# Starting the retention layer's first query/key projection before its RMS norm is finished, with the norm factor folded into the rotary tables, and a new order for the weight ring in that layer

A Trainium2 kernel in raw Bass, reviewed for correctness before it was run.

## The reference

~~~python
import jax, jax.numpy as jnp
from jax import lax
import numpy as np
D_MODEL = 1024
BATCH = 1
SEQ = 256
DEPTH = 2
DEC_BATCH = 8
DEC_SEQ = 4
PAST_LEN = 2048
PAGE_SIZE = 128
N_MIXERS = 2
N_CONV_LAYERS = (DEPTH + N_MIXERS - 1) // N_MIXERS
N_RET_LAYERS = DEPTH // N_MIXERS
CONV_DIM = D_MODEL
CONV_WIDTH = 3
RET_HEADS = 4
RET_DK = D_MODEL // RET_HEADS
RET_DV = 2 * RET_DK
RET_CHUNK = 128
ROPE_BASE = 10000.0
N_MEM = 256
XA_HEADS = 4
XA_DIM = D_MODEL // XA_HEADS
XA_WIDTH = XA_HEADS * XA_DIM
N_GROUPS = 4
EXPERTS_PER_GROUP = 8
N_EXPERTS = N_GROUPS * EXPERTS_PER_GROUP
TOP_K_IN_GROUP = 2
EXPERT_FF = 256
EPS = 1e-6
CONV_MIX_W = 3 * CONV_DIM
CONV_IN = CONV_MIX_W + XA_WIDTH
CONV_OUT_IN = CONV_DIM + XA_WIDTH
RET_MIX_W = 2 * RET_HEADS * RET_DK + 2 * RET_HEADS * RET_DV
RET_IN = RET_MIX_W + XA_WIDTH
RET_OUT_IN = RET_HEADS * RET_DV + XA_WIDTH
kernel_name = 'hybrid_conv_retention_hmoe_step'
def rmsnorm(x, g):
    xf = x.astype(jnp.float32)
    y = xf * lax.rsqrt(jnp.mean(xf * xf, axis=-1, keepdims=True) + EPS) * g.astype(jnp.float32)
    return y.astype(x.dtype)
def rotary(x, pos):
    half = x.shape[-1] // 2
    inv = ROPE_BASE ** (-jnp.arange(half, dtype=jnp.float32) / half)
    ang = pos.astype(jnp.float32)[:, None] * inv[None, :]
    cos = jnp.cos(ang)[None, :, None, :]
    sin = jnp.sin(ang)[None, :, None, :]
    x1, x2 = x[..., :half], x[..., half:]
    return jnp.concatenate([x1 * cos - x2 * sin, x1 * sin + x2 * cos], axis=-1)
def causal_conv(u, state, w):
    T = u.shape[1]
    full = jnp.concatenate([state.astype(u.dtype), u], axis=1)
    y = sum(w[k].astype(u.dtype) * full[:, k:k + T] for k in range(CONV_WIDTH))
    return y, full[:, T:]
def conv_mixer(z, state, w):
    b_gate = z[..., :CONV_DIM]
    c_gate = z[..., CONV_DIM:2 * CONV_DIM]
    v = z[..., 2 * CONV_DIM:3 * CONV_DIM]
    y, new_state = causal_conv(c_gate * v, state, w)
    return b_gate * y, new_state
def retention_scan(q, k, v, s0, log_g):
    B, T = q.shape[0], q.shape[1]
    L = RET_CHUNK if T % RET_CHUNK == 0 else T
    n = T // L
    idx = jnp.arange(L)
    diff = idx[:, None] - idx[None, :]
    decay = jnp.where(diff[None] >= 0,
                      jnp.exp(jnp.maximum(diff, 0)[None].astype(jnp.float32) * log_g[:, None, None]),
                      0.0)
    inner = jnp.exp((idx + 1).astype(jnp.float32)[:, None] * log_g[None, :])
    tail = jnp.exp((L - 1 - idx).astype(jnp.float32)[:, None] * log_g[None, :])
    full = jnp.exp(L * log_g)
    def to_chunks(a):
        return jnp.moveaxis(a.reshape((B, n, L) + a.shape[2:]), 1, 0)
    def step(s, qkv):
        qc, kc, vc = qkv
        scores = jnp.einsum('blhd,bmhd->bhlm', qc, kc) * decay[None]
        o_intra = jnp.einsum('bhlm,bmhe->blhe', scores, vc)
        o_cross = jnp.einsum('blhd,bhde->blhe', qc, s) * inner[None, :, :, None]
        s_new = full[None, :, None, None] * s + jnp.einsum(
            'blhd,blhe->bhde', kc * tail[None, :, :, None], vc)
        return s_new, o_intra + o_cross
    s_fin, o = lax.scan(step, s0, (to_chunks(q), to_chunks(k), to_chunks(v)))
    o = jnp.moveaxis(o, 0, 1).reshape(B, T, RET_HEADS, RET_DV)
    return o, s_fin
def retention_mixer(z, state, pos, gn_g):
    B, T = z.shape[0], z.shape[1]
    qd = RET_HEADS * RET_DK
    vd = RET_HEADS * RET_DV
    q = z[..., :qd].reshape(B, T, RET_HEADS, RET_DK).astype(jnp.float32)
    k = z[..., qd:2 * qd].reshape(B, T, RET_HEADS, RET_DK).astype(jnp.float32)
    v = z[..., 2 * qd:2 * qd + vd].reshape(B, T, RET_HEADS, RET_DV).astype(jnp.float32)
    g = z[..., 2 * qd + vd:2 * qd + 2 * vd].astype(jnp.float32)
    q = rotary(q, pos)
    k = rotary(k, pos) * (RET_DK ** -0.5)
    log_g = jnp.log1p(-jnp.exp2(-5.0 - jnp.arange(RET_HEADS, dtype=jnp.float32)))
    o, s_new = retention_scan(q, k, v, state.astype(jnp.float32), log_g)
    mu = jnp.mean(o, axis=-1, keepdims=True)
    var = jnp.mean(jnp.square(o - mu), axis=-1, keepdims=True)
    o = ((o - mu) * lax.rsqrt(var + EPS)).reshape(B, T, vd) * gn_g.astype(jnp.float32)
    return (jax.nn.silu(g) * o).astype(z.dtype), s_new
def cross_attn(q, mem_k, mem_v):
    B, T = q.shape[0], q.shape[1]
    s = jnp.einsum('bthd,bmhd->bhtm', q.astype(jnp.float32), mem_k.astype(jnp.float32)) * (XA_DIM ** -0.5)
    p = jax.nn.softmax(s, axis=-1)
    o = jnp.einsum('bhtm,bmhd->bthd', p, mem_v.astype(jnp.float32))
    return o.reshape(B, T, XA_WIDTH).astype(q.dtype)
def hier_moe(h, w_group, w_router, w_gate_up, w_down):
    def one_seq(hs):
        hf = hs.astype(jnp.float32)
        lg = hf @ w_group.astype(jnp.float32)
        pg = jax.nn.softmax(lg, axis=-1)
        g = jnp.argmax(lg, axis=-1)
        pg_sel = jnp.take_along_axis(pg, g[:, None], axis=1)[:, 0]
        le = (hf @ w_router.astype(jnp.float32)).reshape(-1, N_GROUPS, EXPERTS_PER_GROUP)
        sel = jnp.take_along_axis(le, g[:, None, None], axis=1)[:, 0]
        pe = jax.nn.softmax(sel, axis=-1)
        topv, topi = lax.top_k(pe, TOP_K_IN_GROUP)
        wts = topv / jnp.sum(topv, axis=-1, keepdims=True) * pg_sel[:, None]
        eidx = g[:, None] * EXPERTS_PER_GROUP + topi
        gate = jnp.sum(jax.nn.one_hot(eidx, N_EXPERTS, dtype=jnp.float32) * wts[..., None], axis=1)
        gu = jnp.einsum('td,edf->tef', hs, w_gate_up)
        act = jax.nn.silu(gu[..., :EXPERT_FF]) * gu[..., EXPERT_FF:] * gate[..., None].astype(hs.dtype)
        return jnp.einsum('tef,efd->td', act, w_down)
    return lax.map(one_seq, h)
def trunk(x, pos, conv_states, ret_states, mem_ks, mem_vs, norm_mix, norm_ffn, conv_w_in, conv_w,
          conv_w_out, ret_w_in, ret_gn, ret_w_out, moe_w_group, moe_w_router, moe_w_gate_up,
          moe_w_down, final_norm):
    B, T = x.shape[0], x.shape[1]
    new_conv, new_ret = [], []
    for i in range(DEPTH):
        h = rmsnorm(x, norm_mix[i])
        j = i // N_MIXERS
        if i % N_MIXERS == 0:
            z = h @ conv_w_in[j]
            mix, ns = conv_mixer(z[..., :CONV_MIX_W], conv_states[j], conv_w[j])
            new_conv.append(ns)
            q_x = z[..., CONV_MIX_W:]
            w_out = conv_w_out[j]
        else:
            z = h @ ret_w_in[j]
            mix, ns = retention_mixer(z[..., :RET_MIX_W], ret_states[j], pos, ret_gn[j])
            new_ret.append(ns)
            q_x = z[..., RET_MIX_W:]
            w_out = ret_w_out[j]
        xa = cross_attn(q_x.reshape(B, T, XA_HEADS, XA_DIM), mem_ks[i], mem_vs[i])
        x = x + jnp.concatenate([mix, xa], axis=-1) @ w_out
        x = x + hier_moe(rmsnorm(x, norm_ffn[i]), moe_w_group[i], moe_w_router[i],
                         moe_w_gate_up[i], moe_w_down[i])
    return rmsnorm(x, final_norm), jnp.stack(new_conv), jnp.stack(new_ret)
def setup_inputs(seed: int = 0) -> dict:
    key = jax.random.key(seed)
    ks = jax.random.split(key, 24)
    f32 = jnp.float32
    def nrm(k, shape, scale):
        return jax.random.normal(k, shape, f32) * scale
    return {
        'x_prompt': nrm(ks[0], (BATCH, SEQ, D_MODEL), 1.0),
        'x_sample': nrm(ks[1], (DEC_BATCH, DEC_SEQ, D_MODEL), 1.0),
        'state_conv': nrm(ks[2], (N_CONV_LAYERS, DEC_BATCH, CONV_WIDTH - 1, CONV_DIM), 1.0),
        'state_ret': nrm(ks[3], (N_RET_LAYERS, DEC_BATCH, RET_HEADS, RET_DK, RET_DV), 0.25),
        'cache_mem_k': nrm(ks[4], (DEPTH, DEC_BATCH, N_MEM, XA_HEADS, XA_DIM), 1.0),
        'cache_mem_v': nrm(ks[5], (DEPTH, DEC_BATCH, N_MEM, XA_HEADS, XA_DIM), 1.0),
        'mem_prompt': nrm(ks[6], (BATCH, N_MEM, D_MODEL), 1.0),
        'norm_mix': 1.0 + nrm(ks[7], (DEPTH, D_MODEL), 0.02),
        'norm_ffn': 1.0 + nrm(ks[8], (DEPTH, D_MODEL), 0.02),
        'mem_norm': 1.0 + nrm(ks[9], (DEPTH, D_MODEL), 0.02),
        'w_mem_kv': nrm(ks[10], (DEPTH, D_MODEL, 2 * XA_WIDTH), D_MODEL ** -0.5),
        'conv_w_in': nrm(ks[11], (N_CONV_LAYERS, D_MODEL, CONV_IN), D_MODEL ** -0.5),
        'conv_w': nrm(ks[12], (N_CONV_LAYERS, CONV_WIDTH, CONV_DIM), CONV_WIDTH ** -0.5),
        'conv_w_out': nrm(ks[13], (N_CONV_LAYERS, CONV_OUT_IN, D_MODEL), CONV_OUT_IN ** -0.5),
        'ret_w_in': nrm(ks[14], (N_RET_LAYERS, D_MODEL, RET_IN), D_MODEL ** -0.5),
        'ret_gn': 1.0 + nrm(ks[15], (N_RET_LAYERS, RET_HEADS * RET_DV), 0.02),
        'ret_w_out': nrm(ks[16], (N_RET_LAYERS, RET_OUT_IN, D_MODEL), RET_OUT_IN ** -0.5),
        'moe_w_group': nrm(ks[17], (DEPTH, D_MODEL, N_GROUPS), D_MODEL ** -0.5),
        'moe_w_router': nrm(ks[18], (DEPTH, D_MODEL, N_EXPERTS), D_MODEL ** -0.5),
        'moe_w_gate_up': nrm(ks[19], (DEPTH, N_EXPERTS, D_MODEL, 2 * EXPERT_FF), D_MODEL ** -0.5),
        'moe_w_down': nrm(ks[20], (DEPTH, N_EXPERTS, EXPERT_FF, D_MODEL), EXPERT_FF ** -0.5),
        'final_norm': 1.0 + nrm(ks[21], (D_MODEL,), 0.02),
    }
def reference(x_prompt, x_sample, state_conv, state_ret, cache_mem_k, cache_mem_v, mem_prompt,
              norm_mix, norm_ffn, mem_norm, w_mem_kv, conv_w_in, conv_w, conv_w_out, ret_w_in,
              ret_gn, ret_w_out, moe_w_group, moe_w_router, moe_w_gate_up, moe_w_down, final_norm):
    B = x_prompt.shape[0]
    mk, mv = [], []
    for i in range(DEPTH):
        kv = rmsnorm(mem_prompt, mem_norm[i]) @ w_mem_kv[i]
        mk.append(kv[..., :XA_WIDTH].reshape(B, N_MEM, XA_HEADS, XA_DIM))
        mv.append(kv[..., XA_WIDTH:].reshape(B, N_MEM, XA_HEADS, XA_DIM))
    mem_k_prompt = jnp.stack(mk)
    mem_v_prompt = jnp.stack(mv)
    pos_prompt = jnp.arange(SEQ, dtype=jnp.int32)
    pos_sample = PAST_LEN + jnp.arange(DEC_SEQ, dtype=jnp.int32)
    conv0 = [jnp.zeros((B, CONV_WIDTH - 1, CONV_DIM), x_prompt.dtype) for _ in range(N_CONV_LAYERS)]
    ret0 = [jnp.zeros((B, RET_HEADS, RET_DK, RET_DV), jnp.float32) for _ in range(N_RET_LAYERS)]
    y_prompt, conv_prompt, ret_prompt = trunk(
        x_prompt, pos_prompt, conv0, ret0,
        [mem_k_prompt[i] for i in range(DEPTH)], [mem_v_prompt[i] for i in range(DEPTH)],
        norm_mix, norm_ffn, conv_w_in, conv_w, conv_w_out, ret_w_in, ret_gn, ret_w_out,
        moe_w_group, moe_w_router, moe_w_gate_up, moe_w_down, final_norm)
    y_sample, conv_sample, ret_sample = trunk(
        x_sample, pos_sample,
        [state_conv[j] for j in range(N_CONV_LAYERS)], [state_ret[j] for j in range(N_RET_LAYERS)],
        [cache_mem_k[i] for i in range(DEPTH)], [cache_mem_v[i] for i in range(DEPTH)],
        norm_mix, norm_ffn, conv_w_in, conv_w, conv_w_out, ret_w_in, ret_gn, ret_w_out,
        moe_w_group, moe_w_router, moe_w_gate_up, moe_w_down, final_norm)
    return (y_prompt, y_sample, conv_prompt, conv_sample, ret_prompt, ret_sample, mem_k_prompt, mem_v_prompt)
_drawn_inputs = setup_inputs
def setup_inputs(seed=0):
    import zlib
    import numpy as np
    out = dict(_drawn_inputs(seed))
    spreads = {}
    factors = {'mem_norm': 2.768, 'ret_gn': 3.099, 'final_norm': 2.752}
    for name, (base, spread) in spreads.items():
        noise = np.random.default_rng([zlib.crc32(name.encode()), seed]).standard_normal(out[name].shape)
        drawn = base * np.exp(spread * noise) if base else spread * noise
        out[name] = __import__('jax').numpy.asarray(drawn.astype(out[name].dtype))
    for name, factor in factors.items():
        out[name] = (out[name] * factor).astype(out[name].dtype)
    return out
~~~

## The kernel before

This version passed the check below.

Parts that the change does not touch are left out, as marked.

~~~python
from contextlib import ExitStack
import numpy as np
import concourse.bass as bass
from concourse import mybir
F32 = mybir.dt.float32
I32 = mybir.dt.int32
U32 = mybir.dt.uint32
ALU = mybir.AluOpType
ACT = mybir.ActivationFunctionType
AX = mybir.AxisListType
P = 128
D = 1024
KD = D // P
TP, NB, NS = 256, 8, 4
TD = NB * NS
T = TP + TD
PAST = 2048
NM = 256
H = 4
DV = 512
FF = 256
NE, NG = 32, 4
EPG = NE // NG
EPS = 1e-6
SLOT = 4096
R = 7
SPILL = 6
CAP = 32
PASSES = -(-T // CAP)
PK = 4
PACKS = NE // PK
SPILL_PE = {"picked": 1, "turned": 2, "gate_up": 3, "gates_turned": 4, "act_turned": 5, "rows": 6}
SPILL_DVE = {"began": 1, "selected": 2, "gated": 3, "x_out": 5, "xt_out": 7, "gates_out": 8, "silu": 9, "act": 10,
             "actT_out": 11, "rows_out": 13, "added": 21}
STEP_PE, STEP_DVE = 14, 20
BIG = 3.0e38
BLK = [(0, 128), (128, 128), (256, 32)]
LOGG = [float(np.log1p(-np.exp2(-5.0 - h))) for h in range(H)]
SEQ_A = ([("kv0", c) for c in range(4)] + [("cin", c) for c in range(8)] + [("kc0", c) for c in range(4)]
         + [("vc0", c) for c in range(4)] + [("cout", c) for c in range(4)] + [("kv1", 0)])
MEMORY_IN = {1: 1, 3: 2, 5: 3}
def pack_sequence(l):
    out = []
    for i in range(PACKS):
        out += [("gu", (l, i, c)) for c in range(4)]
        if l == 0 and i in MEMORY_IN:
            out.append(("kv1", MEMORY_IN[i]))
        out += [("dn", (l, i, n)) for n in range(2)]
    return out
SEQ_B = ([x for h in range(H) for x in [("rin", 3 * h + c) for c in range(3)] + [("st", 2 * h + f) for f in range(2)]]
         + [("rin", 12), ("rin", 13)]
         + [("kc1", c) for c in range(4)] + [("vc1", c) for c in range(4)] + [("rout", c) for c in range(8)])
SEQ = SEQ_A + pack_sequence(0) + SEQ_B + pack_sequence(1)
EXTRA = {("gu", (0, 1, 1)): 0, ("gu", (1, 1, 1)): 1, ("gu", (1, 1, 2)): 2, ("gu", (1, 1, 3)): 3}
RING = [name for name in SEQ if name not in EXTRA]
AT = {name: n for n, name in enumerate(RING)}
SPILL_AT = {("dn", (l, PACKS - 1, 1)): l for l in range(2)}
def constant_columns():
    cols = [("ident", P), ("ones", P), ("tri", P), ("iota", NE), ("cos", T), ("sin", T),
            ("decay", H * 2 * P), ("dmask", TD), ("inner", H * NS), ("tail", 2 * H), ("kvm", 2 * H), ("fold", P),
            ("neghalf", 3), ("eps", 1), ("valid", 3), ("thr", PASSES - 1), ("slots", CAP)]
    at, out = 0, {}
    for n, w in cols:
        out[n] = (at, w)
        at += w
    return out, at
def parameter_columns():
    cols = [("mix0", 8), ("mix1", 8), ("ffn0", 8), ("ffn1", 8), ("mem0", 8), ("mem1", 8), ("final", 8),
            ("gn", 16), ("cw", 24)]
    at, out = 0, {}
    for n, w in cols:
        out[n] = (at, w)
        at += w
    return out, at
CC, NCC = constant_columns()
PC, NPC = parameter_columns()
def build(nc, a):
    with ExitStack() as ctx:
        def sb(name, words, dt=F32):
            return ctx.enter_context(nc.sbuf_tensor(name, [P, words], dt))
        sems = {}
        def S(name):
            if name not in sems:
                sems[name] = ctx.enter_context(nc.semaphore(name))
# ... lines 85 to 87 left out
        par = sb("par", NPC)
        xT_ = sb("xT", KD * T)
        hT_ = sb("hT", KD * T)
        small = sb("small", 96)
        arena = sb("arena", 20992)
        bank = [ctx.enter_context(nc.psum_tensor(f"bank{i}", [P, 512], F32)) for i in range(8)]
# ... lines 94 to 101 left out
        def v3(ap, k):
            return ap.rearrange("p (k t) -> p k t", k=k)
        HM1, KTO, VO, SQO, CATO, PHO, QMO = 0, 2048, 4096, 6144, 8448, 15360, 18688
        xT, hT = v3(xT_[:, :], KD), v3(hT_[:, :], KD)
        hm1 = v3(ar(HM1, KD * NM), KD)
        KT = v3(ar(KTO, 2048), 8)
        V = v3(ar(VO, 2048), 2)
        sq = v3(ar(SQO, KD * T), KD)
        cat = v3(ar(CATO, 24 * T), 24)
        memT = v3(ar(CATO, KD * NM), KD)
        hm0 = v3(ar(CATO + 2048, KD * NM), KD)
        qx = v3(ar(PHO, 8 * T), 8)
        qm_ = ar(QMO, 8 * T)
        qm = v3(qm_, 8)
        qm_diag = qm.rearrange("p h (b x) -> p h b x", x=TD + NS)[:, :, :, 0:NS]
        c_sb = [ar(SQO + 288 * i, T) for i in range(2)]
        full = [ar(SQO + 576 + 306 * i, 306) for i in range(2)]
        yc = [ar(SQO + 1188 + 288 * i, T) for i in range(2)]
        stc = v3(ar(PHO + 2304, 128), 8)
        cvp = v3(ar(PHO + 2432, 16), 8)
        cvs = v3(ar(PHO + 2448, 128), 8)
        Pm = [hT_[:, 256 * i:256 * i + 256] for i in range(2)]
        PT = [v3(hT_[:, 512 + 512 * i:1024 + 512 * i], 2) for i in range(2)]
        od = hT_[:, 1536:1792]
        mx, nb_, rs, rr = (small[:, 9 * i:9 * i + 9] for i in range(4))
        qTh, kTh = v3(ar(PHO, 576), 2), v3(ar(PHO + 576, 576), 2)
        vtok = v3(ar(PHO + 2304, 1024), 2)
        s1, on = v3(ar(HM1, 1024), 2), v3(ar(HM1 + 1024, 1024), 2)
        ktail, ST = v3(ar(SQO, 512), 2), ar(SQO + 512, 384)
        rot = ar(SQO + 896, 288)
        dec = CATO + 16 * T
        vdec, odec, ocr = ar(dec, 512), ar(dec + 512, 512), ar(dec + 1024, 512)
        kvar = [ar(dec + 1536 + 256 * i, 256) for i in range(2)]
        STd = ar(dec + 2048, TD)
        th = [ar(SQO + 1184 + 288 * i, T) for i in range(2)]
        bn6, mv, gv = small[:, 36:48], small[:, 48:52], small[:, 52:56]
        idle = small[0:1, 62:63]
        nrm = ar(PHO + 2752, 576)
        ms, rstd = nrm[:, 0:288], nrm[:, 288:576]
        ro = [PHO]
        def rt(n, dt=F32):
            x = ar(ro[0], n)
            ro[0] += n
            return x if dt == F32 else x.bitcast(dt)
        rlx = v3(rt(120), 3)
        rl = rlx[:, :, 0:NG + NE]
        lgp, gm8, em8, e8 = (v3(rt(24), 3) for _ in range(4))
        gi8, ei8 = (v3(rt(24, U32), 3) for _ in range(2))
        g4 = v3(rt(12), 3)
        gf, ng, ne, gs, es, fr = (rt(3) for _ in range(6))
        pen = v3(rt(12), 3)
        lem = rt(96).rearrange("p (b g e) -> p b g e", b=3, g=NG)
        ef, pe2, idxf = (v3(rt(6), 3) for _ in range(3))
        oh = rt(192).rearrange("p (b k e) -> p b k e", b=3, k=2)
        prod = rt(192).rearrange("p (b k e) -> p b k e", b=3, k=2)
        M, Gm = v3(rt(96), 3), v3(rt(96), 3)
# ... lines 158 to 162 left out
        ROUTE = 1728
        assert ro[0] <= PHO + ROUTE and PHO + ROUTE + 3072 <= 20992
        XGO = CATO + 2048 + SLOT
        htok_ = v3(ar(PHO + ROUTE, 3072), 3)
        htok = [htok_[:, b, :] for b in range(3)]
        yo, xg = ar(CATO, 1024), ar(CATO + 1024, 1024)
        onehot = ar(SQO, 3 * P).rearrange("p (b c s) -> p b c s", b=3, c=PK)
        gated = ar(SQO + 384, 3 * P).rearrange("p (b c s) -> p b c s", b=3, c=PK)
        onehot_m, gated_m = v3(ar(SQO, 3 * P), 3), v3(ar(SQO + 384, 3 * P), 3)
        act_, tg = ar(SQO + 768, FF), ar(SQO + 1024, FF)
        actT = v3(ar(SQO + 1280, FF), 2)
        GT = ar(SQO + (KD - 1) * T, T)
        xgT = v3(ar(XGO, 1024), KD)
# ... lines 176 to 182 left out
        def beside(name):
            half = SLOT // 2
            o = (CATO + 2048, KTO, CATO + 2048)
            kind = EXTRA[name]
            if kind == 3:
# ... lines 188 to 193 left out
        def rin_banks(c):
            return [bank[b][:, 0:T] for b in ((0, 1, 2, 3), None, (0, 1, 0, 1))[c % 3]] if c < 13 else \
                [bank[b][:, 0:T] for b in (4, 5, 4, 5)]
        counts = {}
        block = ctx.enter_context(nc.Block())
        NORM = {"mem": 0, "mix0": 1, "ffn0": 2, "mix1": 3, "ffn1": 4, "final": 5}
        COLLECTED = {"mix0": 0}
        SUMS = {"mem": 0, "mix0": 1, "mix1": 2, "final": 3}
        NORM_DONE = {"mem": 16, "mix0": 24, "mix1": 32, "final": 40}
        def wait_used(eng, name):
            k, c = name
            if k in ("gu", "dn"):
                l, i, part = c
                eng.wait_ge(S("gu_sum" if k == "gu" else "y_sum"), (4 if k == "gu" else 2) * (PACKS * l + i) + part + 1)
                return
            sem, v = {"kv0": ("kv_sum", 2 * (c + 1)), "kv1": ("kv_sum", 8 + 2 * (c + 1)),
                      "cin": ("cin_sum", 4 * (c + 1)), "rin": ("rin_sum", 4 * (c + 1)),
                      "kc0": ("dec_scores", c + 1), "kc1": ("dec_scores", 4 + c + 1),
                      "vc0": ("dec_pv", c + 1), "vc1": ("dec_pv", 4 + c + 1),
                      "cout": ("proj", 2 * (c + 1)), "rout": ("proj", 8 + c + 1),
                      "st": (f"state_stored{c % 2}", 16 * (c // 2 + 1))}[k]
            eng.wait_ge(S(sem), v)
        @block.sync
        def _(sp):
# ... lines 218 to 220 left out
            def source(name):
# ... lines 222 to 226 left out
                if k in ("gu", "dn"):
                    l, i, part = c
                    return a[k][((4 if k == "gu" else 2) * (PACKS * l + i)) + part]
                return a[k][c]
            def spill(L):
# ... lines 232 to 244 left out
            def load_beside(name):
# ... lines 246 to 258 left out
                for q in range(2):
                    sp.dma_start(dst[q], src[:, q * (SLOT // 2):(q + 1) * (SLOT // 2)]).then_inc(S(f"beside{kind}"), 16)
            for name in SEQ:
                if name in EXTRA:
# ... lines 263 to 267 left out
                src = source(name)
                sp.dma_start(slot(n % R)[:, 0:src.shape[1]], src).then_inc(S(f"landed{n % R}"), 16)
                if n == 0:
                    sp.dma_start(xT, a["xT"]).then_inc(S("x_in"), 16)
                if name in SPILL_AT:
                    spill(SPILL_AT[name])
        @block.tensor
        def _(pe):
            def norm_sum(name, n):
                if name in COLLECTED:
                    pe.wait_ge(S("squares_added"), COLLECTED[name] + 1)
# ... lines 279 to 282 left out
            KV_BANKS = ((0, 1, 2, 3, 4, 5, 6, 7), (3, 4, 4, 7, 4, 7, 4, 7))
            def memory_kv(i, j):
# ... lines 285 to 287 left out
                if c < 2:
                    for o in range(2):
                        f = (2 * mb + o) * P
                        for k in range(KD):
                            if i == 0 and j == 0 and o == 0:
                                pe.wait_ge(S("normed"), k + 1)
                            mm = pe.matmul(bank[KV_BANKS[i][j]][:, o * NM:(o + 1) * NM], w[:, k, f:f + P],
                                           src[:, k, :], start=(k == 0), stop=(k == KD - 1), skip_group_check=True)
# ... lines 296 to 402 left out
            def partial_sums(i):
                E = NG + NE
# ... lines 405 to 479 left out
            def turn_act():
                for f in range(2):
                    mm = pe.transpose(bank[3][:, f * P:(f + 1) * P], act_[:, f * P:(f + 1) * P], C("ident"))
                return mm
            def turn_picked(n, src):
                for k in range(4):
                    mm = pe.transpose(bank[n][:, k * P:(k + 1) * P], src[:, (4 * n + k) * P:(4 * n + k + 1) * P],
                                      C("ident"))
                return mm
            def spread(o):
                return pe.matmul(bank[2 + o % 3][:, 0:T], yo[:, o * P:(o + 1) * P], GT, start=True, stop=True)
            def experts(L):
# ... lines 492 to 513 left out
                for i in range(PACKS):
# ... lines 515 to 523 left out
                    if i + 1 < PACKS:
                        pick(i + 1)
                    if L == 0 and i == 0:
                        pe.wait_ge(S("kv1_out"), 2)
                    if L == 0 and i in MEMORY_IN:
                        j = 2 * MEMORY_IN[i]
                        memory_kv(1, j)
# ... lines 531 to 553 left out
                            picked(onehot_m, bank).then_inc(S(f"spill_pe{L}"), 1)
                            pe.wait_ge(S(f"spill_dve{L}"), it * STEP_DVE + SPILL_DVE["x_out"])
                            turn_picked(0, xg_x)
                            turn_picked(1, xg_x).then_inc(S(f"spill_pe{L}"), 1)
                            pe.wait_ge(S(f"spill_dve{L}"), it * STEP_DVE + SPILL_DVE["xt_out"])
                            for c in range(4):
                                pe.wait_ge(S(f"spill_landed{L}"), it * (16 * SPILL) + 16 * SPILL)
                                mm = gate_up_chunk(c, halves(slot(c)), xgT_x)
                            mm.then_inc(S(f"spill_pe{L}"), 1)
                            pe.wait_ge(S(f"spill_dve{L}"), it * STEP_DVE + SPILL_DVE["gated"])
                            turn_gates().then_inc(S(f"spill_pe{L}"), 1)
                            pe.wait_ge(S(f"spill_dve{L}"), it * STEP_DVE + SPILL_DVE["act"])
                            turn_act().then_inc(S(f"spill_pe{L}"), 1)
                            pe.wait_ge(S(f"spill_dve{L}"), it * STEP_DVE + SPILL_DVE["actT_out"])
                            for n in range(2):
                                mm = down_half(n, slot(4 + n))
                            mm.then_inc(S(f"spill_pe{L}"), 1)
                            pe.wait_ge(S(f"spill_dve{L}"), it * STEP_DVE + SPILL_DVE["gates_out"])
                            pe.wait_ge(S(f"spill_dve{L}"), it * STEP_DVE + SPILL_DVE["rows_out"])
                            for o in range(KD):
                                if o >= 3:
                                    pe.wait_ge(S(f"spill_dve{L}"), it * STEP_DVE + (SPILL_DVE["rows_out"] + o - 2))
                                spread(o).then_inc(S(f"spill_pe{L}"), 1)
                            pe.wait_ge(S(f"spill_dve{L}"), it * STEP_DVE + SPILL_DVE["added"])
            def project_in(name, c, src, drained, normed=None):
                outs = rin_banks(c) if name == "rin" else [bank[4 * (c % 2) + o][:, 0:T] for o in range(4)]
                w = landed(pe, (name, c)).rearrange("p (o k n) -> p o k n", o=4, k=KD)
                for o in range(4):
                    drained(c, o)
                    for k in range(KD):
                        if normed and o == 0:
                            pe.wait_ge(S("normed"), normed - KD + k + 1)
                        mm = pe.matmul(outs[o], w[:, o, k, :], src[:, k, :],
                                       start=(k == 0), stop=(k == KD - 1))
                    mm.then_inc(S(name + "_sum"), 1)
            pe.wait_ge(S("const_in"), 32)
            norm_sum("mem", NM)
            pe.wait_ge(S("ms_out"), 1)
            for j in range(4):
                memory_kv(0, j)
            norm_sum("mix0", T)
            for j in range(4, 8):
                if j == 7:
                    pe.wait_ge(S("ms_out"), 2)
                memory_kv(0, j)
            pe.wait_ge(S("kt_out"), 4)
            pe.wait_ge(S("v_out"), 4)
            pe.wait_ge(S("normed"), NORM_DONE["mix0"])
            def conv_drained(c, o):
                if c >= 2 and o == 0:
                    pe.wait_ge(S("conv_out"), c - 1)
                    pe.wait_ge(S("qx_out0"), c - 1)
            for c in range(8):
                project_in("cin", c, hT, conv_drained)
            pe.wait_ge(S("conv_out"), 8)
            pe.wait_ge(S("qx_out0"), 8)
            attention(0)
            project_out(0, 16)
            route(0)
            experts(0)
            pe.wait_ge(S("kv1_out"), 8)
            norm_sum("mix1", T)
            pe.wait_ge(S("ms_out"), 3)
            dec_t = slice(TP, T)
            def state_quad(h, n):
                half, dt = divmod(n, 2)
                pe.wait_ge(S("kvar_ready"), 2 * h + half + 1)
                pe.wait_ge(S("r_vdec"), h + 1)
                if n == 0 and h + 1 < H:
                    pe.wait_ge(S("roped"), h + 2)
                elif n == 0:
                    pe.wait_ge(S("qx_out1"), 1)
                for j in range(4):
                    if n:
                        pe.wait_ge(S("d_state"), 16 * h + 4 * (n - 1) + j + 1)
                    g = slice(32 * j, 32 * j + 32)
                    pe.matmul(bank[j][:, :], kvar[half][g, dt * P:(dt + 1) * P], vdec[g, :],
                              start=True, stop=True).then_inc(S("d_add"), 1)
            def query_drained(c, o):
                h = c // 3
                if h and o < 2:
                    pe.wait_ge(S("r_gg"), 4 * (h - 1) + 3 + o)
                elif h:
                    pe.wait_ge(S("r_s1out"), 2 * (h - 1) + o - 1)
                if h and o == 2:
                    fold_outputs(h - 1)
            def fold_outputs(h):
# ... lines 641 to 644 left out
            def values(h):
                w = v3(landed(pe, ("rin", 3 * h + 1)), KD)
                if h:
                    pe.wait_ge(S("d_odec"), h)
                for b in range(2):
                    if h and b:
                        pe.wait_ge(S("r_head"), h)
                    for k in range(KD):
                        mm = pe.matmul(bank[4 + b][:, :], hT[:, k, b * P:(b + 1) * P], w[:, k, :],
                                       start=(k == 0), stop=(k == KD - 1))
                        if k == KD - 1:
                            mm.then_inc(S("rin_sum"), 1)
                        if h and (b, k) in QUAD_AFTER:
                            state_quad(h - 1, QUAD_AFTER[(b, k)])
                for k in range(KD):
                    g = slice(32 * (k % 4), 32 * (k % 4) + 32)
                    mm = pe.matmul(bank[6][g, :], hT[:, k, dec_t], w[:, k, :], start=(k < 4), stop=(k >= 4),
                                   skip_group_check=True)
                mm.then_inc(S("rin_sum"), 2)
# ... lines 664 to 694 left out
            def gate_drained(c, o):
                h = c // 3
                if o < 2 and h:
                    pe.wait_ge(S("d_state"), 16 * (h - 1) + 13 + o)
                elif o >= 2:
# ... lines 700 to 715 left out
                for c in range(2):
                    mm = pe.matmul(bank[6][:, :], ST[:, (1 + c) * P:(2 + c) * P], vtok[:, c, :],
                                   start=(c == 0), stop=(c == 1))
                mm.then_inc(S("r_o"), 1)
            def cross_states(h):
                for f in range(2):
                    st = landed(pe, ("st", 2 * h + f)).rearrange("p (j d n) -> p j d n", j=4, d=2)
                    for dt in range(2):
                        for j in range(4):
                            b = 4 * f + j
                            pe.matmul(bank[7][32 * j:32 * j + 32, :], qm[:, 2 * h + dt, 32 * b:32 * b + 32],
                                      st[:, j, dt, :], start=(f == 0 and dt == 0), stop=(j > 0 and f == 1 and dt == 1),
                                      skip_group_check=True)
                pe.wait_ge(S("r_std"), h + 1)
                g = slice(32 * h, 32 * h + 32)
                pe.matmul(bank[7][0:TD, :], STd[g, :], vdec[g, :], start=False, stop=True,
                          skip_group_check=True).then_inc(S("d_cross"), 1)
            def turn_outputs(h):
                for c in range(2):
                    pe.wait_ge(S("r_normed"), 2 * h + c + 1)
                    for e in range(4):
                        mm = pe.transpose(bank[5 + c][:, e * P:(e + 1) * P], on[:, c, e * P:(e + 1) * P], C("ident"))
                    mm.then_inc(S("r_oturn"), 1)
            QUAD_AFTER = {(0, 7): 0, (1, 3): 1, (1, 7): 2}
            project_in("rin", 0, hT, query_drained, normed=NORM_DONE["mix1"])
            for h in range(H):
                values(h)
                keys_and_scores(h)
                project_in("rin", 3 * h + 2, hT, gate_drained)
                cross_states(h)
                turn_outputs(h)
                project_in("rin", 3 * h + 3, hT, query_drained)
            def last_drained(c, o):
                if o == 0:
                    pe.wait_ge(S("d_odec"), H)
                    state_quad(H - 1, 0)
                elif o == 1:
                    pe.wait_ge(S("r_head"), H)
                    state_quad(H - 1, 1)
                else:
                    if o == 2:
                        pe.wait_ge(S("r_normed"), 9)
                        for e in range(4):
                            mm = pe.transpose(bank[7][:, e * P:(e + 1) * P], on[:, 0, e * P:(e + 1) * P], C("ident"))
                        mm.then_inc(S("r_oturn"), 1)
                    pe.wait_ge(S("qx_out1"), o)
                    state_quad(H - 1, o)
            project_in("rin", 13, hT, last_drained)
            pe.wait_ge(S("qx_out1"), 5)
            pe.wait_ge(S("d_state"), 64)
# ... lines 766 to 769 left out
            experts(1)
            norm_sum("final", T)
        @block.scalar
        def _(act):
            def squares(name, src, n, ready):
                if SUMS[name]:
                    act.wait_ge(S("sumsq"), SUMS[name])
                act.activation(idle, C("eps")[0:1, :], ACT.Sqrt)
                for k in range(KD):
                    ready(k)
                    act.activation(sq[:, k, 0:n], src[:, k, :], ACT.Square).then_inc(S("squared"), 1)
                act.wait_ge(S("sumsq"), SUMS[name] + 1)
                if SUMS[name]:
                    act.wait_ge(S("normed"), NORM_DONE[name] - 8)
                act.activation(ms[:, 0:n], bank[7][:, 0:n], ACT.Sqrt, scale=1.0 / D, bias=C("eps")) \
                   .then_inc(S("ms_out"), 1)
            def rows_out(i, k):
                if k == 0 and i == 0:
                    act.wait_ge(S("conv_stored"), 32)
                act.wait_ge(S("h_turned"), KD * i + k + 1)
# ... lines 790 to 792 left out
            def residual_squares(i):
                for k in range(KD):
# ... lines 795 to 800 left out
                    act.wait_ge(S("res_add"), KD * i + k + 1)
                    act.activation(sq[:, k, :], xT[:, k, :], ACT.Square).then_inc(S("squared"), 1)
            def memory_kv():
                for j in range(4):
                    act.wait_ge(S("kv_sum"), j + 1)
                    act.activation(KT[:, 2 * j:2 * j + 2, :], v3(bank[j][:, :], 2), ACT.Copy).then_inc(S("kt_out"), 1)
            def memory_ahead(c):
# ... lines 808 to 811 left out
                for j in (2 * c, 2 * c + 1):
                    act.wait_ge(S("kv_sum"), 8 + j + 1)
                    dst = KT[:, 2 * j:2 * j + 2, :] if c < 2 else v3(V[:, j % 2, (c - 2) * 512:(c - 1) * 512], 2)
                    act.activation(dst, v3(bank[(3, 4, 4, 7, 4, 7, 4, 7)[j]][:, :], 2), ACT.Copy) \
                       .then_inc(S("kv1_out"), 1)
# ... lines 817 to 823 left out
            def store_state(h, f):
                act.wait_ge(S("d_state"), 16 * h + 8 * (f + 1))
                if h:
                    act.wait_ge(S(f"state_stored{f}"), 16 * h)
                act.dma_start(a["out_rs"][2 * h + f], slot(AT[("st", 2 * h + f)] % R)) \
                    .then_inc(S(f"state_stored{f}"), 16)
            def attention(i):
                act.wait_ge(S("normed"), NORM_DONE[f"mix{i}"])
                act.activation(idle, C("eps")[0:1, :], ACT.Exp)
                for j in range(9):
# ... lines 834 to 917 left out
            experts(0)
            squares("mix1", xT, T, lambda k: act.wait_ge(S("y_added"), KD * (PACKS - 1) + k + 1))
            for h in range(H):
                c = 3 * h + 1
# ... lines 922 to 968 left out
            experts(1)
            squares("final", xT, T, lambda k: act.wait_ge(S("y_added"), KD * PACKS + KD * (PACKS - 1) + k + 1))
        @block.vector
        def _(dve):
            def V_(ins):
                chain(dve, "vector_chain", ins)
            def add_square(name, n, k):
# ... lines 976 to 981 left out
                else:
                    ins.then_inc(S("squares_added"), 1)
            def norm(name, src, dests, n):
                dve.wait_ge(S("ms_out"), SUMS[name] + 1)
                V_(dve.reciprocal(rstd[:, 0:n], ms[:, 0:n]))
                for dst, gname in dests:
                    for k in range(KD):
                        dve.scalar_tensor_tensor(out=dst[:, k, :], in0=src[:, k, :], scalar=G(gname)[:, k:k + 1],
                                                 in1=rstd[:, 0:n], op0=ALU.mult, op1=ALU.mult) \
                           .then_inc(S("normed"), 1)
            def memory_kv():
                for j in range(4, 8):
# ... lines 994 to 996 left out
            def attention(i, xo):
# ... lines 998 to 1008 left out
                def normalise(j):
                    dve.wait_ge(S("exp_done"), 9 * i + j + 1)
                    V_(dve.reciprocal(rr[:, j:j + 1], rs[:, j:j + 1]))
                    dve.tensor_scalar(Pm[j % 2], Pm[j % 2], rr[:, j:j + 1], None, ALU.mult).then_inc(S("p_ready"), 1)
                def pv_out(h):
                    dve.wait_ge(S("pv_sum"), 4 * i + h + 1)
# ... lines 1015 to 1056 left out
            def route(i):
                E = NG + NE
# ... lines 1059 to 1127 left out
            def experts(L):
# ... lines 1129 to 1173 left out
                with dve.If(more > 0):
                    dve.wait_ge(S("y_added"), KD * PACKS * L + KD * PACKS)
                    dve.memset(cmx[0:1, :], 0.0).then_inc(S(f"spill_dve{L}"), 1)
                    with dve.Fori(0, more) as p:
                        dve.tensor_scalar(rk, rk, -float(CAP), None, ALU.add).then_inc(S(f"spill_shift{L}"), 1)
                        with dve.Fori(0, PACKS) as i:
                            it = p * PACKS + i
# ... lines 1181 to 1210 left out
            def group_norm(srcs, dests, ready, h):
                n = len(srcs)
                for q in range(n):
                    ready(q)
                    V_(dve.bn_stats(bn6[:, 6 * q:6 * q + 6], srcs[q]))
                    V_(dve.bn_aggr(mv[:, 2 * q:2 * q + 2], bn6[:, 6 * q:6 * q + 6]))
                dve.tensor_scalar(mv[:, 1:2 * n:2], mv[:, 1:2 * n:2], EPS, None, ALU.add).then_inc(S("r_var"), 1)
                dve.wait_ge(S("r_pow"), h + 1)
                V_(dve.tensor_scalar(gv[:, 2:2 + n], gv[:, 0:n], 0.5, None, ALU.mult))
                for q in range(n):
                    dve.tensor_scalar(dests[q], srcs[q], mv[:, 2 * q:2 * q + 1], gv[:, 2 + q:3 + q],
                                      ALU.subtract, ALU.mult).then_inc(S("r_normed"), 1)
            def states_out(h, n):
                f, dt = divmod(n, 2)
                st = slot(AT[("st", 2 * h + f)] % R).rearrange("p (j d n) -> p j d n", j=4, d=2)
                if dt == 0:
                    landed(dve, ("st", 2 * h + f))
                for j in range(4):
                    dve.wait_ge(S("d_add"), 16 * h + 4 * n + j + 1)
                    dve.scalar_tensor_tensor(out=st[:, j, dt, :], in0=st[:, j, dt, :],
                                             scalar=float(np.exp(NS * LOGG[h])), in1=bank[j][:, :],
                                             op0=ALU.mult, op1=ALU.add).then_inc(S("d_state"), 1)
            dve.wait_ge(S("const_in"), 32)
            dve.wait_ge(S("mem_in"), 16)
            norm("mem", memT, ((hm0, "mem0"), (hm1, "mem1")), NM)
            dve.wait_ge(S("x_in"), 16)
            for k in range(KD):
                add_square("mix0", T, k)
            norm("mix0", xT, ((hT, "mix0"),), T)
            memory_kv()
            V_(dve.memset(qm_, 0.0))
            for c in range(8):
# ... lines 1243 to 1249 left out
                dve.tensor_copy(fd[:, :, 0:2], stc[:, c, :].rearrange("p (b t) -> p b t", b=NB))
                dve.wait_ge(S("c_out"), c + 1)
                dve.wait_ge(S("cin_sum"), 4 * c + 2)
                dve.tensor_tensor(f[:, 2:258], c_sb[c % 2][:, 0:TP], bk[1][:, 0:TP], ALU.mult)
                V_(dve.tensor_tensor(fd[:, :, 2:6], c_sb[c % 2][:, TP:T].rearrange("p (b t) -> p b t", b=NB),
                                     bk[1][:, TP:T].rearrange("p (b t) -> p b t", b=NB), ALU.mult))
                w = G("cw")[:, 3 * c:3 * c + 3]
                dve.tensor_scalar(y[:, 0:TP], f[:, 0:TP], w[:, 0:1], None, ALU.mult)
                V_(dve.tensor_scalar(yd, fd[:, :, 0:4], w[:, 0:1], None, ALU.mult))
                for q in (1, 2):
                    dve.scalar_tensor_tensor(out=y[:, 0:TP], in0=f[:, q:TP + q], scalar=w[:, q:q + 1],
                                             in1=y[:, 0:TP], op0=ALU.mult, op1=ALU.add)
                    V_(dve.scalar_tensor_tensor(out=yd, in0=fd[:, :, q:q + 4], scalar=w[:, q:q + 1], in1=yd,
                                                op0=ALU.mult, op1=ALU.add))
                dve.tensor_copy(cvp[:, c, :], f[:, 256:258])
                dve.tensor_copy(cvs[:, c, :].rearrange("p (b t) -> p b t", b=NB), fd[:, :, 4:6])
                dve.wait_ge(S("cin_sum"), 4 * c + 3)
                dve.tensor_tensor(cat[:, c, :], y, bk[2], ALU.mult).then_inc(S("conv_out"), 1)
            dve.wait_ge(S("conv_out"), 8)
            dve.wait_ge(S("qx_out0"), 8)
            attention(0, 8)
            residual(0)
            route(0)
            experts(0)
            norm("mix1", xT, ((hT, "mix1"),), T)
            V_(dve.memset(qm_, 0.0))
            cos, sin = C("cos"), C("sin")
            def rope(h):
                bk = rin_banks(3 * h)
                for n, dst in ((0, qTh), (2, kTh)):
                    dve.wait_ge(S("rin_sum"), 12 * h + n + 2)
                    V_(dve.tensor_tensor(dst[:, 0, :], bk[n], cos, ALU.mult))
                    V_(dve.tensor_tensor(rot, bk[n + 1], sin, ALU.mult))
                    V_(dve.tensor_tensor(dst[:, 0, :], dst[:, 0, :], rot, ALU.subtract))
                    V_(dve.tensor_tensor(dst[:, 1, :], bk[n], sin, ALU.mult))
                    V_(dve.tensor_tensor(rot, bk[n + 1], cos, ALU.mult))
                    V_(dve.tensor_tensor(dst[:, 1, :], dst[:, 1, :], rot, ALU.add))
                inner = C("inner")[:, h * NS:(h + 1) * NS]
                for dt in range(2):
                    ins = dve.tensor_tensor(qm_diag[:, 2 * h + dt],
                                            qTh[:, dt, TP:T].rearrange("p (b s) -> p b s", s=NS),
                                            inner.unsqueeze(1).to_broadcast([P, NB, NS]), ALU.mult)
                    if dt == 0:
                        V_(ins)
                ins.then_inc(S("roped"), 1)
            def gate(n):
                dve.wait_ge(S("r_tanh"), n + 1)
                dve.wait_ge(S("r_gg"), n + 1)
                dve.scalar_tensor_tensor(out=cat[:, n, :], in0=th[n % 2], scalar=1.0, in1=cat[:, n, :],
                                         op0=ALU.add, op1=ALU.mult).then_inc(S("r_gate"), 1)
            for h in range(H):
                rope(h)
                if h:
                    for n in range(4):
                        states_out(h - 1, n)
                dve.wait_ge(S("r_kturn"), h + 1)
                for c in range(2):
                    dve.tensor_scalar(ktail[:, c, :], bank[7][:, c * 256:(c + 1) * 256],
                                      C("tail")[:, 2 * h + c:2 * h + c + 1], None, ALU.mult).then_inc(S("r_ktail"), 1)
                dve.wait_ge(S("r_scores"), h + 1)
                decay = C("decay")[:, 2 * h * P:2 * (h + 1) * P]
# ... lines 1311 to 1316 left out
                for f in range(2):
                    dve.tensor_scalar(kvar[f], bank[5][:, 0:256], C("kvm")[:, 2 * h + f:2 * h + f + 1], None,
                                      ALU.mult).then_inc(S("kvar_ready"), 1)
                gate(4 * h)
# ... lines 1321 to 1350 left out
            experts(1)
            norm("final", xT, ((hT, "final"),), T)
        @block.gpsimd
        def _(pool):
# ... lines 1355 to 1388 left out
            for q in range(2):
                ks = slice(4 * q, 4 * q + 4)
                pool.wait_ge(S("normed"), NORM_DONE["final"] - 4 + 4 * q)
                pool.dma_start(a["out_y"][:, ks], hT[:, ks]).then_inc(S("y_stored"), 16)
            pool.wait_ge(S("y_stored"), 32)
            pool.wait_ge(S("conv_stored"), 32)
# ... lines 1395 to 1400 left out
OUTS = {"out_y": (P, KD, T), "out_cvp": (P, 8, 2), "out_cvs": (P, 8, 16), "out_rp": (H, P, 2, DV),
# ... lines 1402 to 1408 left out
def constants():
# ... lines 1410 to 1420 left out
    pos = np.concatenate([np.arange(TP), np.tile(PAST + np.arange(NS), NB)]).astype(f)
# ... lines 1422 to 1495 left out
def kernel(**inputs):
# ... lines 1497 to 1501 left out
    a = {n: nc.dram_tensor("in_" + n, v.shape, mybir.dt.from_np(v.dtype), kind="ExternalInput").ap()
         for n, v in arrays.items()}
    for n, shape in OUTS.items():
        a[n] = nc.dram_tensor(n, shape, F32, kind="ExternalOutput").ap()
# ... lines 1506 to 1509 left out
~~~

## The change

The first projection of the retention layer no longer waits for the RMS norm. The vector engine writes `early`, the residual times the norm's gain. The tensor engine projects that for head 0, with the sum of squares issued after the first output tile. Since the norm factor is one number per token, it is multiplied into head 0's cosine and sine tables (`cosr`, `sinr`), and the full `hT` is formed while the projection runs. The ring order in `SEQ_B` now places each head's two state blocks after `rin 3h+3`, which for the first three heads holds the next head's query/key weights.

~~~diff
--- before.py
+++ after.py
@@ -46,10 +46,11 @@
         if l == 0 and i in MEMORY_IN:
             out.append(("kv1", MEMORY_IN[i]))
         out += [("dn", (l, i, n)) for n in range(2)]
     return out
-SEQ_B = ([x for h in range(H) for x in [("rin", 3 * h + c) for c in range(3)] + [("st", 2 * h + f) for f in range(2)]]
-         + [("rin", 12), ("rin", 13)]
+SEQ_B = ([("rin", 0)]
+         + [x for h in range(H) for x in [("rin", 3 * h + c) for c in (1, 2, 3)] + [("st", 2 * h + f) for f in range(2)]]
+         + [("rin", 13)]
          + [("kc1", c) for c in range(4)] + [("vc1", c) for c in range(4)] + [("rout", c) for c in range(8)])
 SEQ = SEQ_A + pack_sequence(0) + SEQ_B + pack_sequence(1)
 EXTRA = {("gu", (0, 1, 1)): 0, ("gu", (1, 1, 1)): 1, ("gu", (1, 1, 2)): 2, ("gu", (1, 1, 3)): 3}
 RING = [name for name in SEQ if name not in EXTRA]
@@ -129,8 +130,10 @@
         s1, on = v3(ar(HM1, 1024), 2), v3(ar(HM1 + 1024, 1024), 2)
         ktail, ST = v3(ar(SQO, 512), 2), ar(SQO + 512, 384)
         rot = ar(SQO + 896, 288)
         dec = CATO + 16 * T
+        early = v3(ar(CATO + 2048, KD * T), KD)
+        cosr, sinr = ar(SQO + 1184, T), ar(SQO + 1472, T)
         vdec, odec, ocr = ar(dec, 512), ar(dec + 512, 512), ar(dec + 1024, 512)
         kvar = [ar(dec + 1536 + 256 * i, 256) for i in range(2)]
         STd = ar(dec + 2048, TD)
         th = [ar(SQO + 1184 + 288 * i, T) for i in range(2)]
@@ -574,19 +577,21 @@
                                 if o >= 3:
                                     pe.wait_ge(S(f"spill_dve{L}"), it * STEP_DVE + (SPILL_DVE["rows_out"] + o - 2))
                                 spread(o).then_inc(S(f"spill_pe{L}"), 1)
                             pe.wait_ge(S(f"spill_dve{L}"), it * STEP_DVE + SPILL_DVE["added"])
-            def project_in(name, c, src, drained, normed=None):
+            def project_in(name, c, src, drained):
                 outs = rin_banks(c) if name == "rin" else [bank[4 * (c % 2) + o][:, 0:T] for o in range(4)]
                 w = landed(pe, (name, c)).rearrange("p (o k n) -> p o k n", o=4, k=KD)
                 for o in range(4):
                     drained(c, o)
                     for k in range(KD):
-                        if normed and o == 0:
-                            pe.wait_ge(S("normed"), normed - KD + k + 1)
+                        if src is early and o == 0:
+                            pe.wait_ge(S("early"), k + 1)
                         mm = pe.matmul(outs[o], w[:, o, k, :], src[:, k, :],
                                        start=(k == 0), stop=(k == KD - 1))
                     mm.then_inc(S(name + "_sum"), 1)
+                    if src is early and o == 0:
+                        norm_sum("mix1", T)
             pe.wait_ge(S("const_in"), 32)
             norm_sum("mem", NM)
             pe.wait_ge(S("ms_out"), 1)
             for j in range(4):
@@ -611,10 +616,8 @@
             project_out(0, 16)
             route(0)
             experts(0)
             pe.wait_ge(S("kv1_out"), 8)
-            norm_sum("mix1", T)
-            pe.wait_ge(S("ms_out"), 3)
             dec_t = slice(TP, T)
             def state_quad(h, n):
                 half, dt = divmod(n, 2)
                 pe.wait_ge(S("kvar_ready"), 2 * h + half + 1)
@@ -736,9 +739,10 @@
                     for e in range(4):
                         mm = pe.transpose(bank[5 + c][:, e * P:(e + 1) * P], on[:, c, e * P:(e + 1) * P], C("ident"))
                     mm.then_inc(S("r_oturn"), 1)
             QUAD_AFTER = {(0, 7): 0, (1, 3): 1, (1, 7): 2}
-            project_in("rin", 0, hT, query_drained, normed=NORM_DONE["mix1"])
+            project_in("rin", 0, early, query_drained)
+            pe.wait_ge(S("normed"), NORM_DONE["mix1"])
             for h in range(H):
                 values(h)
                 keys_and_scores(h)
                 project_in("rin", 3 * h + 2, hT, gate_drained)
@@ -1270,13 +1274,24 @@
             attention(0, 8)
             residual(0)
             route(0)
             experts(0)
-            norm("mix1", xT, ((hT, "mix1"),), T)
+            for k in range(KD):
+                dve.tensor_scalar(early[:, k, :], xT[:, k, :], G("mix1")[:, k:k + 1], None, ALU.mult) \
+                   .then_inc(S("early"), 1)
             V_(dve.memset(qm_, 0.0))
-            cos, sin = C("cos"), C("sin")
+            dve.wait_ge(S("ms_out"), SUMS["mix1"] + 1)
+            V_(dve.reciprocal(rstd, ms))
+            dve.tensor_tensor(cosr, C("cos"), rstd, ALU.mult).then_inc(S("turned_cos"), 1)
+            dve.tensor_tensor(sinr, C("sin"), rstd, ALU.mult).then_inc(S("turned_cos"), 1)
+            dve.wait_ge(S("early"), KD)
+            for k in range(KD):
+                dve.tensor_tensor(hT[:, k, :], early[:, k, :], rstd, ALU.mult).then_inc(S("normed"), 1)
             def rope(h):
                 bk = rin_banks(3 * h)
+                cos, sin = (C("cos"), C("sin")) if h else (cosr, sinr)
+                if h == 0:
+                    dve.wait_ge(S("turned_cos"), 2)
                 for n, dst in ((0, qTh), (2, kTh)):
                     dve.wait_ge(S("rin_sum"), 12 * h + n + 2)
                     V_(dve.tensor_tensor(dst[:, 0, :], bk[n], cos, ALU.mult))
                     V_(dve.tensor_tensor(rot, bk[n + 1], sin, ALU.mult))
~~~

## The check

The check is the build for the chip, then a run in the instruction-level simulator with its race detector on. The run must end, and the outputs must be finite and agree with the reference within bounds. The ways it can end:

A. it passes
B. a data race: two accesses to the same memory (SBUF, PSUM or DRAM) that nothing orders, a PSUM bank conflict among them
C. a semaphore race: a wait that different increments can meet, or an increment or clear that is not ordered with a wait and can change what the wait sees
D. deadlock or hang: instructions wait on each other for ever, whether the build finds the cycle, the simulator stops, or the run times out
E. NaN or inf turns up in an output or on the way
F. wrong values: finite, but they differ from the reference by more than the check allows
G. a read of memory that was never written or still holds another tile's data, or an access out of bounds
H. the build refuses the kernel: no space, an operand or instruction that the hardware rules do not allow, or a check of the builder such as low-precision accumulation
I. the chip stops the program with an error

## The review, before the run

**Algebra.** `rstd` is the same on all partitions and varies by token. `(x·g)W·rstd` inside the rotation therefore equals the reference, and only `rope` reads head 0's banks. `hT = early * rstd` does the same two multiplies as the old fused instruction.

**Ring order.** With b the position of `rin 0`, head h has `rin 3h+1, 3h+2, 3h+3` at b+1+5h to b+3+5h. Its states are at b+4+5h and b+5+5h.
- The load seven places after `st 2h` is `rin 3h+7`, needed only in `values(h+2)`. State h is finished and stored during round h+1.
- `rin 13` (b+21) waits for `st 4`. `vc1 0` and `vc1 1` (b+26, b+27) wait for `st 6` and `st 7`, whose quads run inside `project_in("rin", 13)`.
- `rin_sum` still rises by four per chunk in order, and slots follow `AT`. No cycle appears.

**Progress.** `early` needs nothing from this norm. PE takes eight `early` counts, does tile 0, then `norm_sum`. ACT gives `ms_out` 3, and DVE then adds eight to `normed`, 24 to 32, which matches `NORM_DONE["mix1"]`. `turned_cos` reaches 2. No deadlock.

**Buffers found safe.**
- `early` is CATO+2048..4352, inside `cat` rows 7 to 15 and below `dec` at 4608. Row 7 is first written in head 1, after PE's `normed` wait.
- That region's earlier extra `gu` block was read by PE in pack 1, long before the DVE writes.
- `cosr` and `sinr` overlay `sq` rows 4 to 6. They are written after `ms_out`, so PE has read the squares.
- They also share bytes with `th`. ACT writes `th` only after `rin 2` sums, which PE issues after the head-0 keys. Those need `roped`.
- `vtok` overlays `rstd`. `values(0)` follows `pe.wait_ge(S("normed"), NORM_DONE["mix1"])`.
- `memset(qm_)` now runs before `ms_out`. PE's reads of `htok` there precede sums that DVE has already waited for.
- Banks 0 to 3: `early` ≥ 1 completes after the last DVE bank reads. Without a spill, bank 7 is covered by `gt_out`, which PE waits for in the last `combine`.

**Least trusted: the read of `xT` in the new loop.** `dve.tensor_scalar(early[:, k, :], xT[:, k, :], ...)` comes directly after `experts(0)`, whose last pack adds into `xT` on the same engine and signals `y_added`. The old `norm("mix1", ...)` began with a wait on `ms_out`. ACT reaches that count only after waiting for all eight last `y_added` counts, so it ordered the adds before the read. The new loop has no wait.

Program order on VectorE does not make a read-after-write safe; the Trainium skill's VectorE page says a semaphore is needed. This kernel follows that rule everywhere visible. It uses `V_` chains, `wait_ge(S("early"), KD)` before `early` is read back, and `wait_ge(S("turned_cos"), 2)` although eight instructions lie between.

The spread uses three banks (`bank[2 + o % 3]`). If the ordinary packs wait as the spill path does, spread 7 waits for add 4. DVE's wait for spread 7 then orders adds 0 to 4, but adds 5, 6 and 7 have no path back to DVE before `early` reads tiles 5, 6 and 7.

The visible `dve.wait_ge(S("y_added"), KD * PACKS * L + KD * PACKS)` stands inside `dve.If(more > 0)`, so it does not cover a run without spill. At about 18 tokens per expert against `CAP` 32, spill may not occur. Only a wait or an explicit drain in the omitted tail of `experts`, or a detector that accepts same-engine order at a distance of eight, would close this.

Numerics, shapes and uninitialised reads look clean. Two more semaphores are a small risk.

Chances: A 0.32, B 0.56, C 0.02, D 0.04, E 0.01, F 0.02, G 0.01, H 0.02, I 0.00

Forecast: B

## The result

The version failed with a data race.

~~~text
RaceCondition: Single-core race (core 0)
READ(xT) without proper synchronization with prior op WRITE(xT) which is DVE instruction #379, but this READ is only synchronized with DVE instructions through #378.
Prior Instruction I-6359 : DVE TensorTensor wait:S[spread]>=62 out=[dt.float32@xT_set+1440:[[2304, 128], [1, 288]]] in=[dt.float32@xT_set+1440:[[2304, 128], [1, 288]], dt.float32@bank4_set:[[512, 128], [1, 288]]] op=AluOpType.add  update:S[y_added]++1
Current Instruction I-6489 : DVE TensorScalarPtr out=[dt.float32@arena_set+11936:[[20992, 128], [1, 288]]] in=[dt.float32@xT_set+1440:[[2304, 128], [1, 288]], dt.float32@par_set+13:[[96, 128], [1, 1]]] op0=AluOpType.mult reverse0=False op1=AluOpType.bypass reverse1=False apply_transpose=False is_tensor_scalar_addr=False is_scalar_tensor_tensor=False is_tensor_tensor_scan=False negate_second_output=False  update:S[early]++1
~~~

## The repair

A later version passed the same check. Against the failing version:

~~~diff
--- before.py
+++ after.py
@@ -1269,18 +1269,19 @@
                 dve.tensor_copy(cvs[:, c, :].rearrange("p (b t) -> p b t", b=NB), fd[:, :, 4:6])
                 dve.wait_ge(S("cin_sum"), 4 * c + 3)
                 dve.tensor_tensor(cat[:, c, :], y, bk[2], ALU.mult).then_inc(S("conv_out"), 1)
             dve.wait_ge(S("conv_out"), 8)
             dve.wait_ge(S("qx_out0"), 8)
             attention(0, 8)
             residual(0)
             route(0)
             experts(0)
+            dve.wait_ge(S("y_added"), KD * PACKS)
             for k in range(KD):
                 dve.tensor_scalar(early[:, k, :], xT[:, k, :], G("mix1")[:, k:k + 1], None, ALU.mult) \
                    .then_inc(S("early"), 1)
             V_(dve.memset(qm_, 0.0))
             dve.wait_ge(S("ms_out"), SUMS["mix1"] + 1)
             V_(dve.reciprocal(rstd, ms))
             dve.tensor_tensor(cosr, C("cos"), rstd, ALU.mult).then_inc(S("turned_cos"), 1)
             dve.tensor_tensor(sinr, C("sin"), rstd, ALU.mult).then_inc(S("turned_cos"), 1)
             dve.wait_ge(S("early"), KD)
~~~

## Why

**The fault.** The new vector-engine loop reads the residual with no wait in front of it:

`dve.tensor_scalar(early[:, k, :], xT[:, k, :], G("mix1")[:, k:k + 1], None, ALU.mult)`

It follows `experts(0)` directly. The message shows one of that call's last adds into `xT`, a VectorE instruction that signals `y_added`. The loop waits on no count that includes it.

**Reading the message.**
- The prior write goes to `xT_set+1440`. With 288 words per tile, 1440 / 288 = 5, so it is tile 5.
- Its wait is `S[spread]>=62`. With eight spreads per pack, 62 = 7·8 + 6, so it is the sixth spread (o = 5) of the eighth and last pack. The source `bank4_set` agrees with `bank[2 + o % 3]`, since 2 + 5 % 3 = 4.
- The current read writes `arena_set+11936`. `early` starts at 8448 + 2048 = 10496, and 11936 − 10496 = 1440, so it is k = 5 of the new loop. The operand `par_set+13` agrees, because "mix1" starts at column 8.

**Why exactly tile 5.** The tool says the read is ordered with VectorE only through #378, while the add to tile 5 is #379. Three banks serve the spreads, so the spread with o = 7 reuses bank 3, which o = 4 had used. PE must see add 4 before that spread, and VectorE then waits for the spread before add 7. That route carries knowledge of adds 0 to 4 back to VectorE and stops there. The PE waits of the ordinary packs are not printed. The spill path's `rows_out` wait has this form, and #378 fits it.

Tiles 0 to 4 therefore passed. Tiles 6 and 7 have the same gap by this count, but the run stopped at tile 5.

**What the old code had.** `norm("mix1", ...)` began with `dve.wait_ge(S("ms_out"), SUMS[name] + 1)`. ACT gives that count after squaring all eight tiles, each behind a wait on `y_added` up to KD·(PACKS−1)+8 = 64. The long way round through ACT and PE ordered the adds before the read. Moving the read ahead of `ms_out`, which is the purpose of the change, removed this order along with the delay.

The wait on `y_added` visible in `experts` stands inside `with dve.If(more > 0):`. It orders nothing when the branch is not taken, and the message is consistent with that path.

**The repair.** One line, `dve.wait_ge(S("y_added"), KD * PACKS)`, stands before the loop. KD·PACKS = 64, and layer 0's packs add 8·8 = 64, so the count is met only when the last add has completed. This is a true wait on the producers' completion, so it is a cure and not a way of quieting the check. It holds the loop until the last add has completed, and the loop still does not wait for the norm.

The remaining change is the same in the passing version: the `SEQ_B` order, `norm_sum` inside `project_in`, the rotary tables, `turned_cos` and the `NORM_DONE` wait. None of it had a part in this failure.

**Not settled.** Spill adds are counted by `spill_dve`, as the `"added"` entry shows. Whether omitted lines order those adds with the new read is not shown. The message suggests that layer 0's spill branch was skipped in the failing run, since its `y_added` wait would have ordered the add. The failing run stopped before layer 1's branch, and nothing shows whether the passing run took it.

## On a chip

The Trainium skill's VectorE page says that program order does not make a same-engine read-after-write safe, so the missing wait is a real gap in what the kernel guarantees. The same page reports that one intervening VectorE instruction removed the stale reads in the cases measured, and here at least seven lie between the add and the read of one tile (for tile 5, adds 6 and 7, then reads 0 to 4), so actual harm looks unlikely. Neither version was run on a chip.

## The review in hindsight

The review was right in letter and place. The deciding step was to ask what the deleted wait had carried: "ACT reaches that count only after waiting for all eight last `y_added` counts, so it ordered the adds before the read. The new loop has no wait." It then counted the bank rotation and predicted that, if the ordinary packs wait as the spill path does, adds 0 to 4 are ordered while 5, 6 and 7 are not. The message agrees for tile 5 with "through #378"; the run stopped before tiles 6 and 7.

It also saw that the visible `y_added` wait is conditional on a spill. The 0.32 left for a pass rested on two stated unknowns: the omitted tail of `experts`, and whether the detector accepts same-engine order at a distance. The run closed both. No real flaw shows in the argument, and its list of safe buffers is consistent with the later pass under the same check.

## What to carry to other kernels

When work is moved ahead of a wait, list everything that wait ordered through other engines, not only the value it was named for. Here `ms_out` also told VectorE that its own adds had completed. A read on the same engine still needs a wait that cannot be met before the writer has completed, or an explicit drain. Count how far the existing handshakes reach: with three rotating banks they left, by that count, the last three of eight tiles uncovered, and the tool reported the first of these. A wait inside a runtime `If` does not cover the path that skips it.
